# A change to a kernel

A Trainium2 kernel in raw Bass. Each change is traced through the code before it is run; then its result is given, and at the end why.

## The inputs

From the reference program:

~~~python
D_MODEL = 1024
BATCH = 1
SEQ = 512
DEPTH = 1
N_HEADS = 16
HEAD_DIM = 64
N_KV = 4
GROUP = N_HEADS // N_KV
ROPE_DIM = HEAD_DIM // 4
ROPE_THETA = 500000.0
CMP_BLOCK = 32
CMP_STRIDE = 16
CMP_HIDDEN = 4 * HEAD_DIM
SEL_BLOCK = 64
SEL_TOPK = 16
WINDOW = 512
Q_BLOCK = 128
CONV_DIM = D_MODEL
CONV_WIDTH = 31
D_FF = ((8 * D_MODEL // 3 + 255) // 256) * 256
EPS = 1e-6
SPLIT_SIZES = [N_HEADS * HEAD_DIM] + [N_KV * HEAD_DIM] * 6 + [3 * N_HEADS, CONV_DIM, CONV_DIM, D_MODEL, D_MODEL]
IN_COLS = sum(SPLIT_SIZES)
_first_inputs = first_inputs
_narrow_inputs = first_inputs
POOL_WINDOWS = (2, 4, 8, 16)
N_POOL_GROUPS = 4
POOL_WIDTH = D_MODEL // 2
POOL_GROUP = POOL_WIDTH // N_POOL_GROUPS
POOL_OUT_GROUP = D_MODEL // N_POOL_GROUPS
DN_HEADS = 8
DN_HEAD_DIM = 128
DN_WIDTH = DN_HEADS * DN_HEAD_DIM
CONV_K = 4
CHUNK = 64
D_FF_2 = 4 * D_MODEL
PLE_DIM = 256
LN_EPS = 1e-5
RMS_EPS = 1e-6
L2_EPS = 1e-6
DEEPNORM_ALPHA = (2.0 * DEPTH) ** 0.25
QKV_WIDTH = 3 * DN_WIDTH
def setup_inputs(seed=0):
    out = dict(first_inputs(seed))
    for name, value in second_inputs(seed + 1).items():
        if name != "x":
            out[name + "_2"] = value
    for name, value in third_inputs(seed + 2).items():
        if name != "x":
            out[name + "_3"] = value
    return out
def setup_inputs(seed=0):
    import zlib
    import numpy as np
    out = dict(_drawn_inputs(seed))
    spreads = {}
    factors = {'g_mix_3': 2.69, 'g_pe_3': 19.821, 'sinks_3': 4.763, 'rel_bias_3': 4.497}
    for name, (base, spread) in spreads.items():
        noise = np.random.default_rng([zlib.crc32(name.encode()), seed]).standard_normal(out[name].shape)
        drawn = base * np.exp(spread * noise) if base else spread * noise
        out[name] = __import__('jax').numpy.asarray(drawn.astype(out[name].dtype))
    for name, factor in factors.items():
        out[name] = (out[name] * factor).astype(out[name].dtype)
    return out
~~~

## The kernel

This version passes the check below. Parts that the changes do not touch are left out, as marked.

~~~python
import math
from contextlib import ExitStack
import numpy as np
import concourse.bass as bass
from concourse import mybir
F32 = mybir.dt.float32
F32R = mybir.dt.float32r
I32 = mybir.dt.int32
ALU = mybir.AluOpType
ACT = mybir.ActivationFunctionType
AX = mybir.AxisListType
P = 128
S = 512
D = 1024
KT = D // P
TT = S // P
NH, DH, NKV = 16, 64, 4
GROUP = NH // NKV
TAPS = 31
ROPED = [12, 13, 10, 11, 8, 9, 0, 1, 2, 3, 4, 5, 6, 7]
SWAPS = ((2, 3, 4), (5, 6, 7), (8, 9), (10, 11), (12, 13))
NCMP = 31
# ... lines 23 to 35 left out
    first, count, n = {}, {}, 0
# ... lines 37 to 41 left out
def places(*named):
    at, n = {}, 0
    for name, k in named:
        at[name] = n
        n += k
    return at, n
COLS = {
# ... lines 49 to 54 left out
CONSTS = {
# ... lines 56 to 64 left out
def constants():
    c = np.zeros((3, P, N_CONSTS), np.float32)
    def put(block, name, a):
        a = np.asarray(a, np.float32).reshape(P, -1)
        at = CONSTS[block][0][name]
# ... lines 70 to 85 left out
    first = (m % 2 == 1) & (k == m - 1)
# ... lines 87 to 99 left out
def build(nc, t, out, blocks=(1, 2, 3)):
    ctx = ExitStack()
    FIRST, COUNT, LAST, n_units = plan(blocks)
    with ctx:
        def sb(name, shape, dt=F32):
            return ctx.enter_context(nc.sbuf_tensor(name, shape, dt))
        def sem(name):
            return ctx.enter_context(nc.semaphore(name))
        psum = ctx.enter_context(nc.psum_tensor("bank", [P, 8 * 512], F32))
        bank = [psum[:, 512 * i:512 * i + 512] for i in range(8)]
# ... lines 110 to 112 left out
        X = sb("X", [P, KT, S])
        with nc.sbuf_tensor("act_f", [P, 4 * KT * S], F32) as act_f:
# ... lines 115 to 122 stand in the diff
        cst = sb("cst", [P, N_CONSTS])
# ... lines 124 to 130 stand in the diff
            return cols[:, bass.ds(COLS[block][0][name] + i, n)]
        def const(block, name, n=1, i=0):
# ... lines 133 to 145 stand in the diff
            at[0] += n
            assert at[0] <= BIG, at[0]
            return big[:, a:a + n]
# ... lines 149 to 165 stand in the diff
        CW2V = region(2 * DH).rearrange("p (c d) -> p c d", c=2)
        CST = region(4)
        CMP_FACTOR = region(8).rearrange("p (b q) -> p b q", b=2)
        MX = region(16).rearrange("p (b k) -> p b k", b=2)
        SUMS = region(8).rearrange("p (b k) -> p b k", b=4)
        FACTOR = region(2)
        HID = stat.rearrange("p a t -> p (a t)")[:, 0:4 * 124].rearrange("p (m c n) -> p m c n", m=2, c=2)
        at[0] = 0
        PAD = 3
        QKV = region(24 * (S + PAD)).rearrange("p (c t) -> p c t", t=S + PAD)
# ... lines 176 to 181 left out
        U_POOL = region(4 * (S + 16)).rearrange("p (c t) -> p c t", t=S + 16)
        WIN = region(2 * (S + 16)).rearrange("p (c t) -> p c t", t=S + 16)
        BA = region(TT * 16).rearrange("p (q c) -> p q c", q=TT)
        at[0] = after_heads
# ... lines 186 to 190 left out
        UM, ATT, KG = ([tile4(), tile4()] for _ in range(3))
        VNEW, RHS, ST = region(P), region(P), region(P)
        XM, EG = stat[:, 0].rearrange("p (q n) -> p q n", q=TT), stat[:, 1]
        VB = tmp[:, 2:4].rearrange("p b (q n) -> p b q n", q=TT)
        spare = act_f[:, 2 * KT * S:].rearrange("p (b c t) -> p b c t", b=2, t=S)[:, :, 4:8]
# ... lines 196 to 202 stand in the diff
        BIAS = region(8 * 256).rearrange("p (h n) -> p h n", h=8)
        LS = region(8 * S).rearrange("p (b a t) -> p b a t", b=2, a=TT)
        BIAS_T = LS[:, 1].rearrange("p a t -> p (a t)").rearrange("p (h n) -> p h n", h=8)
        SC = region(2 * S).rearrange("p (b n k) -> p b n k", b=2, n=2)
        P3 = SC.rearrange("p b n k -> p b (n k)")
        PTB = region(S).rearrange("p (n k) -> p n k", n=2)
        SW = region(16).rearrange("p (x b n) -> p x b n", x=4, b=2)
# ... lines 210 to 220 left out
        params_in, consts_in = sem("params_in"), sem("consts_in")
        x_in = sem("x_in")
        w_loaded = [sem("w_loaded_even"), sem("w_loaded_odd")]
        w_hi_ready, w_lo_ready = sem("w_hi_ready"), sem("w_lo_ready")
        mm_done = sem("mm_done")
        act_read, dve_read = sem("act_read"), sem("dve_read")
        sq_ready, sq_summed, mean_ready = sem("sq_ready"), sem("sq_summed"), sem("mean_ready")
        sq_added, x_summed = sem("sq_added"), sem("x_summed")
        var_ready, rstd_ready, centered = sem("var_ready"), sem("rstd_ready"), sem("centered")
        full_made, hi_made, lo_made = sem("full_made"), sem("hi_made"), sem("lo_made")
# ... lines 231 to 243 stand in the diff
        sw_qk, sw_kept, sw_neg, sw_exp, sw_scaled, sw_tr, sw_pt, sw_pv, masks_made_3, later_added, pads_zero_3, gates_open = (
            sem(n) for n in ("sw_qk", "sw_kept", "sw_neg", "sw_exp", "sw_scaled", "sw_tr", "sw_pt", "sw_pv", "masks_made_3",
                             "later_added", "pads_zero_3", "gates_open"))
        rel_in, rel_fill, bias_sum, bias_kept, bias_out, bias_in, kb_in, bias_turned, bias_placed = (
            sem(n) for n in ("rel_in", "rel_fill", "bias_sum", "bias_kept", "bias_out", "bias_in", "kb_in",
                             "bias_turned", "bias_placed"))
        pooled_mm, z_gate, gated_2, relu_made, p_in, x_added = (
            sem(n) for n in ("pooled_mm", "z_gate", "gated_2", "relu_made", "p_in", "x_added"))
        rope_sin, o_read, normed = sem("rope_sin"), sem("o_read"), sem("normed")
        masks_made = sem("masks_made")
        gate_scaled, proj_done, proj_kept = sem("gate_scaled"), sem("proj_done"), sem("proj_kept")
        tok_tr, tok_kept = sem("tok_tr"), sem("tok_kept")
        chunk_ready = sem("chunk_ready")
        window_step, pooled, conv4_tap, conv4_done, silu_done, pool_scaled = (
            sem(n) for n in ("window_step", "pooled", "conv4_tap", "conv4_done", "silu_done", "pool_scaled"))
        l2_sq, l2_sum, lr_done = (sem(n) for n in ("l2_sq", "l2_sum", "lr_done"))
        beta_made, sp_in, sp_log, dec_ready, gc_sum, gc_kept, rows_made, rows_tr, rows_kept, decays, rows_out = (
            sem(n) for n in ("beta_made", "sp_in", "sp_log", "dec_ready", "gc_sum", "gc_kept", "rows_made", "rows_tr", "rows_kept",
                             "decays", "rows_out"))
        rows_in = [sem("rows_in_even"), sem("rows_in_odd")]
# ... lines 264 to 279 left out
        def _(sp):
# ... lines 281 to 288 left out
        def _(pool):
# ... lines 290 to 299 left out
            def decay_arguments(h):
                rows = RB[:, h % 2].rearrange("p x (q n) -> p x q n", q=TT)
# ... lines 302 to 318 left out
            else:
                heads, end = FIRST["pool_w"], FIRST["pool_w"] + 18
# ... lines 321 to 346 left out
        def _(a):
            c = Count()
            def link(ins):
                ins.then_inc(act_step, 1)
                a.wait_ge(act_step, c.add("step"))
# ... lines 352 to 361 left out
            def split_hi(U, u):
                a.wait_ge(w_loaded[u], (U - u) * 8 + 16)
                a.wait_ge(mm_done, U - 1)
                a.copy(w_hi[:, u].rearrange("p k n -> p (k n)"), raw[:, u]).then_inc(w_hi_ready, 1)
# ... lines 366 to 495 left out
            def block_1():
# ... lines 497 to 504 left out
                a.activation(COS, COS, ACT.Sin, bias=const(1, "half_pi"), scale=-1.0).then_inc(rope_table, 1)
                gated("conv_gate", ACT.Sigmoid)
                def keep_qk(i, u, U, s):
                    a.wait_ge(mm_done, U + 1)
                    a.copy(QK[:, bass.ds(2 * i + u, 1), :].rearrange("p a t -> p (a t)"), bank[s][:]).then_inc(act_read, 1)
                loop("qk", keep_qk)
                c.add("read", 16)
                def pairs_of_positions():
                    a.wait_ge(roped, 2)
                    for m in range(2):
                        for g in range(NKV):
# ... lines 516 to 527 stand in the diff
                tables(SILU)
                for k in range(8):
                    U = FIRST["compress"] + k
                    split_hi(U + 1, (U + 1) % 2)
                    if k % 2:
# ... lines 533 to 547 stand in the diff
                a.wait_ge(blocks_made, 4)
                def keep_gate(p, at):
                    a.wait_ge(mm_done, FA + p + 1)
# ... lines 551 to 556 stand in the diff
                    tables(SILU)
                    for k in range(first, end):
                        a.wait_ge(centered, base + KT + k + 1)
                        if k >= 2:
                            a.wait_ge(lo_made, KT + k - 1)
                        a.activation(tmp[:, k % 2], Z_OUT[:, k], ACT.Silu, bias=col(1, "conv_nb", k),
                                     scale=col(1, "conv_ng", k)).then_inc(full_made, 1)
                def exps(n):
                    b, kw = n % 2, (n % 4 + 1) * P
                    a.wait_ge(neg_ready, n + 1)
                    if n >= 2:
                        a.wait_ge(tr_done, n - 1)
# ... lines 569 to 575 stand in the diff
                    a.wait_ge(tr_done, n + 1)
                    if n >= 2:
                        a.wait_ge(pv_done, n - 1)
                    kw = (qt + 1) * P
                    for j in range(2):
                        a.copy(PT[:, n % 2, j, 0:kw], bank[6 * j][:, 0:kw]).then_inc(pt_act, 1)
                    if qt == 0:
                        a.copy(PCT[:, h % 2, 0:3 * P], bank[0][:, P:4 * P])
                        a.copy(PCT[:, h % 2, 3 * P:4 * P], bank[6][:, P:2 * P]).then_inc(c_kept, 1)
                def compressed_exp(h):
                    a.wait_ge(c_shifted, h + 1)
                    a.activation(PC[:, :, 0:NCMP], PC[:, :, 0:NCMP], ACT.Exp, scale=0.125).then_inc(c_exp, 1)
                compressed_exp(0)
                for n in range(NH * TT + 1):
# ... lines 590 to 593 left out
                    if n % 8 == 2 and n // 8 < 6:
                        split_hi(FA + 3 + n // 8, (FA + 3 + n // 8) % 2)
# ... lines 596 to 598 left out
                        keep_pt(n - 1)
                a.wait_ge(lo_made, KT)
# ... lines 601 to 617 stand in the diff
                    if k == 7:
                        silus(4, 8, base)
                c.add("centered", 2 * KT)
                c.add("read", 8)
                def residual_back(i, u, U, s):
                    if u == 1:
                        a.wait_ge(merged, 2 * i + 1)
                        a.dma_start(X[:, bass.ds(2 * i, 1), :], t["x"][:, bass.ds(2 * i, 1), :]).then_inc(x_back, 16)
                loop("conv_out", residual_back)
                a.wait_ge(merged, 8)
                a.dma_start(X[:, 1:KT:2], t["x"][:, 1:KT:2]).then_inc(x_back, 16)
# ... lines 629 to 647 left out
            def block_2():
# ... lines 649 to 677 left out
                for k in range(24):
# ... lines 679 to 684 left out
                    if k == 22:
                        tables(LOG_EXP)
                        a.wait_ge(l2_sum, 16)
                        a.activation(HT[:, 5:7].rearrange("p x q h -> p (x q h)"), bank[5][:, 0:64], ACT.Ln,
                                     bias=const(2, "eps")).then_inc(lr_done, 1)
# ... lines 690 to 708 left out
                def decay(h):
                    a.wait_ge(rb_masked, h + 1)
                    to = RB[:, h % 2, 0:2].rearrange("p x t -> p (x t)")
# ... lines 712 to 833 left out
            def block_3():
# ... lines 835 to 847 left out
                for k in range(12):
# ... lines 849 to 851 left out
                    if 4 <= k < 8:
                        for h in range(2):
                            rows = slice(h * DH, h * DH + DH)
# ... lines 855 to 864 left out
                for g in range(2):
                    rows = slice(g * DH, g * DH + DH)
# ... lines 867 to 899 left out
                def window_pt(w):
# ... lines 901 to 903 left out
                    lo = P if w % 2 == 0 else 0
# ... lines 905 to 955 left out
        def _(v):
            c = Count()
            def link(ins):
                ins.then_inc(dve_step, 1)
                v.wait_ge(dve_step, c.add("step"))
# ... lines 961 to 1061 left out
            def scaled_operands(name, dst):
                first, n = FIRST[name], COUNT[name] // 2
                reads, used, made = c["act_read"], c["dve_read"], c["made"]
                with v.Fori(0, n) as i:
                    v.wait_ge(mm_done, first + 2 * i + 1)
                    v.tensor_tensor(tmp[:, 2], bank[first % 2][:], stat[:, 1], ALU.mult).then_inc(gate_scaled, 1)
                    v.wait_ge(mm_done, first + 2 * i + 2)
                    v.wait_ge(lo_made, made + i)
                    v.tensor_tensor(tmp[:, 3], bank[(first + 1) % 2][:], stat[:, 1], ALU.mult).then_inc(dve_read, 1)
# ... lines 1071 to 1074 left out
                    hi = HI[dst][:, bass.ds(i, 1), :].rearrange("p a t -> p (a t)")
                    lo = LO[dst][:, bass.ds(i, 1), :].rearrange("p a t -> p (a t)")
                    v.tensor_copy(hi, tmp[:, 3]).then_inc(hi_made, 1)
                    v.wait_ge(hi_made, made + i + 1)
                    v.tensor_tensor(lo, tmp[:, 3], hi.bitcast(F32), ALU.subtract).then_inc(lo_made, 1)
                c.add("act_read", n)
                c.add("dve_read", n)
                c.add("full", n)
# ... lines 1083 to 1089 stand in the diff
                link(v.tensor_copy(ang, tmp[:, 3].bitcast(I32)))
                link(v.tensor_scalar(ang, ang, const(1, "freq"), None, ALU.mult))
                link(v.tensor_scalar(turns, ang, 1.0 / (2 * np.pi), None, ALU.mult))
# ... lines 1093 to 1105 left out
                def conv_taps(first, end, acc_of):
                    for n in range(first, end):
                        i, j, b = n // (2 * TAPS), n % (2 * TAPS) // 2, n % 2
                        k = 2 * i + b
                        src, acc, w = Z[:, k, j:j + S], acc_of(b), col(1, "conv_w", TAPS * k + j)
                        if j:
                            v.wait_ge(conv_tap, 2 * (TAPS - 1) * i + 2 * j + b - 1)
                        else:
                            v.wait_ge(dve_read, k + 1)
                            if i:
                                v.wait_ge(conv_done, 2 * i + b - 1)
                        if j == 0:
                            v.tensor_scalar(acc, src, w, col(1, "conv_b", k), ALU.mult, ALU.add).then_inc(conv_tap, 1)
                        elif j < TAPS - 1:
# ... lines 1120 to 1126 stand in the diff
                    if i == 1:
                        v.wait_ge(pad_cleared, 1)
                    if 1 <= i < KT - 1:
                        conv_taps(PER_GATE * (i - 1), PER_GATE * i, in_psum)
                c.add("dve_read", 8)
                conv_taps(PER_GATE * (KT - 2), EARLY, in_psum)
                v.wait_ge(rope_table, 3)
                link(v.tensor_scalar(SIN, SIN, const(1, "rope_s"), None, ALU.mult))
                def blocks_with_positions(m):
                    full = tmp[:, 2:4].rearrange("p a t -> p (a t)")[:, 0:8 * 124]
                    v.wait_ge(pair_keys_in, 16 * 16)
                    for half in range(2):
# ... lines 1139 to 1145 left out
                        hi = HI[B].rearrange("p c t -> p (c t)")[:, at_c:at_c + 8 * 124]
                        lo = LO[B].rearrange("p c t -> p (c t)")[:, at_c:at_c + 8 * 124]
                        link(v.tensor_copy(hi, full))
                        v.tensor_tensor(lo, full, hi.bitcast(F32), ALU.subtract).then_inc(blocks_made, 1)
                        v.wait_ge(blocks_made, 2 * m + half + 1)
                for k, chunk in enumerate(ROPED):
                    v.wait_ge(swapped, k + 1)
                    v.tensor_tensor(tmp[:, k % 2], bank[2 + k % 2][:], SIN, ALU.mult).then_inc(rope_sin, 1)
                    link(v.tensor_tensor(QK[:, chunk], QK[:, chunk], COS, ALU.mult))
                    v.wait_ge(rope_sin, k + 1)
                    v.tensor_tensor(QK[:, chunk], QK[:, chunk], tmp[:, k % 2], ALU.add).then_inc(roped, 1)
                    if k == 7:
# ... lines 1158 to 1178 stand in the diff
                    o = bank[7][:, (n % 2) * 256:(n % 2) * 256 + 3 * DH].rearrange("p (x d) -> p x d", x=3)
                    to = O_TOK[:, h // 2 % 2, qt, (h % 2) * DH:(h % 2) * DH + DH]
                    v.wait_ge(exp_done, 2 * n + 2)
                    link(v.reciprocal(FACTOR, SUMS[:, n % 4, :]))
                    link(v.tensor_tensor(FACTOR, FACTOR, V_TOK[:, 4, qt, NH + h:h + 2 * NH + 1:NH], ALU.mult))
                    v.wait_ge(pv_done, n + 1)
                    link(v.tensor_scalar(to, o[:, 0], FACTOR[:, 0:1], None, ALU.mult))
                    link(v.scalar_tensor_tensor(to, o[:, 1], FACTOR[:, 1:2], to, ALU.mult, ALU.add))
                    v.scalar_tensor_tensor(to, o[:, 2], CMP_FACTOR[:, h % 2, qt:qt + 1], to, ALU.mult, ALU.add).then_inc(combined, 1)
                def per_row(x):
# ... lines 1189 to 1195 stand in the diff
                    v.tensor_tensor(PC[:, :, 0:NCMP], sc, per_row(CST), ALU.subtract).then_inc(c_shifted, 1)
                def compressed_sum(h):
                    to = CMP_FACTOR[:, h % 2]
                    v.wait_ge(c_exp, h + 1)
                    link(v.tensor_reduce(to, PC[:, :, 0:NCMP], AX.X, ALU.add))
                    link(v.reciprocal(to, to))
                    link(v.tensor_tensor(to, to, V_TOK[:, 4, :, h:h + 1].rearrange("p q a -> p (q a)"), ALU.mult))
                def keep_heads(hp):
                    v.wait_ge(o_turned, hp + 1)
                    v.tensor_copy(TURNED[:, hp], bank[3]).then_inc(o_read, 1)
                N = NH * TT
                v.wait_ge(pads_zero, 3)
                compressed_shift(0)
                for n in range(N + 3):
# ... lines 1210 to 1214 left out
                        compressed_sum(0)
                    if n % 4 == 2 and n // 4 + 1 < NH:
# ... lines 1217 to 1224 stand in the diff
                v.wait_ge(o_read, 8)
                v.wait_ge(conv_done, KT)
# ... lines 1227 to 1230 left out
                for k in range(KT):
                    v.tensor_tensor(Z_OUT[:, k], Z_OUT[:, k], stat[:, 1], ALU.mult).then_inc(centered, 1)
                split(KT, lambda k, to: None, B)
                v.wait_ge(act_read, reads + 8)
                v.wait_ge(attn_gate_open, 8)
                first, made, used = FIRST["conv_out"], c["made"], c["dve_read"]
                with v.Fori(0, 4) as i:
                    for u in range(2):
                        n = 2 * i + u
                        z = Z[:, bass.ds(n, 1), TAPS - 1:].rearrange("p a t -> p (a t)")
                        hi = HI[A][:, bass.ds(n, 1), :].rearrange("p a t -> p (a t)")
                        lo = LO[A][:, bass.ds(n, 1), :].rearrange("p a t -> p (a t)")
                        g = GA[:, bass.ds(n, 1), :].rearrange("p a t -> p (a t)")
                        v.tensor_tensor(g, g, TURNED[:, bass.ds(n, 1), :].rearrange("p a t -> p (a t)"), ALU.mult).then_inc(attn_gated, 1)
# ... lines 1245 to 1285 left out
            def squared_relu(name, dst, scaled=False):
# ... lines 1287 to 1289 left out
                with v.Fori(0, 4) as i:
                    for u in range(2):
# ... lines 1292 to 1306 left out
                        hi = HI[dst][:, bass.ds(n, 1), :].rearrange("p a t -> p (a t)")
                        lo = LO[dst][:, bass.ds(n, 1), :].rearrange("p a t -> p (a t)")
# ... lines 1309 to 1315 left out
            def block_2():
# ... lines 1317 to 1326 left out
                for g in range(4):
                    v.wait_ge(act_read, reads + g + 1)
                    src = U_POOL[:, g]
                    w = 1
                    for r in range(g + 1):
                        dst = WIN[:, r % 2]
                        link(v.tensor_tensor(dst[:, 16:], src[:, 16:], src[:, 16 - w:16 - w + S], ALU.add))
                        src, w = dst, 2 * w
# ... lines 1335 to 1357 left out
                def conv4(i):
                    v.wait_ge(act_read, reads + 5 + 2 * i + 2)
                    for j in range(4):
                        for b in range(2):
                            k = 2 * i + b
                            src = QKV[:, k, j:j + S]
# ... lines 1364 to 1489 left out
                with v.Fori(0, 4) as i:
                    for u in range(2):
# ... lines 1492 to 1494 left out
                        hi = HI[B][:, bass.ds(n, 1), :].rearrange("p a t -> p (a t)")
                        lo = LO[B][:, bass.ds(n, 1), :].rearrange("p a t -> p (a t)")
# ... lines 1497 to 1657 left out
        def _(pe):
# ... lines 1659 to 1666 left out
            def mean():
                pe.wait_ge(x_summed, c.add("x_summed", KT - 1))
                pe.matmul(bank[6][:], ones, stat[:, 0], start=True, stop=True).then_inc(mean_ready, 1)
# ... lines 1670 to 1754 left out
            def block_1():
# ... lines 1756 to 1769 left out
                for k in range(8):
# ... lines 1771 to 1774 left out
                    for kt in range(KT):
                        at_c = 2048 * m + (8 * half + kt) * 124
                        hi = HI[B].rearrange("p c t -> p (c t)")[:, at_c:at_c + 124]
                        lo = LO[B].rearrange("p c t -> p (c t)")[:, at_c:at_c + 124]
# ... lines 1779 to 1786 left out
                for g in range(NKV):
                    for mt in range(2):
                        ins = pe.matmul(bank[7][0:NCMP, g * DH:(g + 1) * DH], HID[:, 1, mt, g * NCMP:(g + 1) * NCMP], CW2V[:, mt],
                                        start=mt == 0, stop=mt == 1)
                ins.then_inc(cmp_sum, 1)
                FA = FIRST["attn_gate"]
                banks_free()
                for p in range(2):
                    unit(FA + p, (FA + p) % 2, A)
# ... lines 1796 to 1824 stand in the diff
                    if k == 0:
                        pe.wait_ge(w_lo_ready, U + 1)
# ... lines 1827 to 1830 left out
                def transposes(n):
                    h, qt, b = n // 4, n % 4, n % 2
# ... lines 1833 to 1835 left out
                    if qt == 0:
                        pe.wait_ge(c_exp, h + 1)
                        for q in range(TT):
                            to = bank[0][:, P + q * P:2 * P + q * P] if q < 3 else bank[6][:, P:2 * P]
# ... lines 1840 to 1846 left out
                def values(n):
                    h, qt, b = n // 4, n % 4, n % 2
# ... lines 1849 to 1851 left out
                    if n:
                        pe.wait_ge(combined, n)
                    o = bank[7][:, b * 256:b * 256 + 3 * DH].rearrange("p (x d) -> p x d", x=3)
                    for j in range(2):
                        for k in range(qt + 1):
                            pe.matmul(o[:, j], PT[:, b, j, k * P:k * P + P],
                                      V_TOK[:, 2 * j + g // 2, k, (g % 2) * DH:(g % 2) * DH + DH], start=k == 0, stop=k == qt)
                    pe.matmul(o[:, 2], PCT[:, h % 2, qt * P:qt * P + P], VC_T[:, g * DH:(g + 1) * DH],
                              start=True, stop=True).then_inc(pv_done, 1)
                def turn_heads(hp):
                    pe.wait_ge(combined, 8 * hp + 8)
                    for q in range(TT):
                        ins = pe.transpose(bank[3][:, q * P:q * P + P], O_TOK[:, hp % 2, q], ident)
# ... lines 1865 to 1873 stand in the diff
                    if n < N:
                        scores(n)
# ... lines 1876 to 1883 left out
                    if n >= 2:
                        values(n - 2)
# ... lines 1886 to 1898 stand in the diff
                single("attn_out", dve_read, A, fresh=True)
                for q in range(3):
# ... lines 1901 to 1952 left out
            def block_2():
# ... lines 1954 to 1958 left out
                def length_squares(k):
                    pe.wait_ge(l2_sq, k + 1)
                    for q in range(TT):
                        at = k // 8 * 32 + q * 8 + k % 8
# ... lines 1963 to 2134 left out
            def block_3():
# ... lines 2136 to 2161 left out
                def suffix(m):
# ... lines 2163 to 2165 left out
                    ins = pe.matmul(o[:, 0:w], const(3, "minus_sum", 128), LS[:, h % 2, st, 0:w], start=False, stop=st == 3,
                                    skip_group_check=True)
# ... lines 2168 to 2173 left out
                def values(m):
# ... lines 2175 to 2178 left out
                    pe.matmul(bank[5][:, st * P:], VP[:, h, st], tmp[:, m % 4, 0:S - P * st], start=m % 8 == 0, stop=m % 8 == 7,
                              skip_group_check=True).then_inc(pv3_done, 1)
# ... lines 2181 to 2282 left out
    q, kc, vc, ks, vs, kw, vw, ng, ua, ub, ga, gc = [units(w[:, a:b]) for a, b in zip(edges[:-1], edges[1:])]
# ... lines 2284 to 2314 left out
        at = COLS[block][0][name] + i
# ... lines 2316 to 2368 left out
~~~

## The check

Each version is built for the chip and then run in the instruction-level simulator with its race detector on. The run must end, and the outputs must be finite and agree with the reference within bounds. A version can fail by a data race, a semaphore race, a deadlock, NaN or inf, wrong values, a read of memory that it has not written, or a refusal by the build. The simulator fills memory that was never written with NaN and refuses most reads of bytes that still belong to an earlier tile.

## Change 1, to the kernel above

~~~diff
--- before.py
+++ after.py
@@ -115,8 +115,9 @@
             pass
         act = sb("act", [P, 2, 2, KT, S], F32R)
         BIG = 21616
-        MASKS = 2 * P + TT * NCMP
-        with nc.sbuf_tensor("mask_r", [P, MASKS + 4 * S], F32R) as mask_r:
+        NC2 = NCMP + 1
+        MASKS = 3 * P + TT * NC2 + 2 * NKV * NC2
+        with nc.sbuf_tensor("big_r", [P, BIG], F32R) as big_r:
             pass
         big = sb("big", [P, BIG])
         cols = sb("cols", [P, N_COLS])
@@ -124,7 +125,7 @@
         tmp = sb("tmp", [P, 4, S])
         stat = sb("stat", [P, 2, S])
         HI, LO = (act[:, 0, 0], act[:, 1, 0]), (act[:, 0, 1], act[:, 1, 1])
-        EMB = mask_r[:, MASKS:].rearrange("p (x c t) -> p x c t", x=2, t=S)
+        EMB = big_r[:, 2 * P:2 * P + 4 * S].rearrange("p (x c t) -> p x c t", x=2, t=S)
         HI, LO = HI + (EMB[:, 0],), LO + (EMB[:, 1],)
         A, B, E = 0, 1, 2
         def col(block, name, i=0, n=1):
@@ -133,13 +134,19 @@
             at = CONSTS[block][0][name] + i
             return cst[:, at:at + n]
         ident, ones = const(1, "ident", 128), const(1, "ones", 128)
-        IDENT_R, CAUSAL_R, CMP_MASK_R = mask_r[:, 0:P], mask_r[:, P:2 * P], mask_r[:, 2 * P:MASKS]
-        def keys_padded(branch, parity, g):
-            return act[:, 1, branch, 4 * parity + g].bitcast(F32)
+        IDENT_R, CAUSAL_R, CAUSAL_2R = big_r[:, 0:P], big_r[:, P:2 * P], big_r[:, P:3 * P]
+        CMP_MASK_R = big_r[:, 3 * P:3 * P + TT * NC2]
+        KC_R = big_r[:, 3 * P + TT * NC2:MASKS].rearrange("p (x g n) -> p x g n", x=2, g=NKV)
+        KEYS = act[:, 1].rearrange("p x c t -> p (x c t)").rearrange("p (g x n) -> p g x n", g=NKV, x=2)
+        def key_half(g, x, branch, half):
+            return KEYS[half * DH:half * DH + DH, g, x].rearrange("p (k j c) -> p k j c", j=2, c=P)[:, :, branch]
         def score_tile(n):
             kw = (n % 4 + 1) * P
-            step = kw if kw <= 256 else 512
-            return psum[:, 1024 + 1024 * (n % 2):][:, 0:2 * step].rearrange("p (j k) -> p j k", j=2)[:, :, 0:kw]
+            return psum[:, 1024 + 1024 * (n % 2):][:, 0:2 * kw]
+        def score_branches(n):
+            return score_tile(n).rearrange("p (k j c) -> p j k c", j=2, c=P)
+        def by_tile(x):
+            return x.rearrange("p (k c) -> p k c", c=P)
         at = [MASKS]
         def region(n):
             a = at[0]
@@ -149,17 +156,23 @@
         ZW = S + TAPS - 1
         Z = region(KT * ZW).rearrange("p (c t) -> p c t", t=ZW)
         Z_OUT = Z[:, :, TAPS - 1:]
+        QUERIES = big_r[:, at[0]:at[0] + 16 * S].rearrange("p (h t) -> p h t", t=S)
         QK = region(16 * S).rearrange("p (c t) -> p c t", t=S)
         V_TOK = region(5 * TT * P).rearrange("p (u t f) -> p u t f", u=5, t=TT)
         GA = X
-        TURNED = QK[:, 8:16]
+        TURNED = QK[:, 0:8]
+        Q_RAW, K_RAW = X[:, 3], X[:, 4:8]
+        def query_parts(h):
+            p, o = (h % 2) * DH, (1 - h % 2) * DH
+            return QUERIES[p:p + DH, h], QUERIES[o:o + DH, h], (Q_RAW if h < 2 else QK[:, h // 2])[p:p + DH]
+        def key_raw(g, branch):
+            return by_tile(K_RAW[(g % 2) * DH:(g % 2) * DH + DH, 2 * branch + g // 2])
         SCR = region(4 * S)
         COS, SIN = SCR[:, 0:S], SCR[:, S:2 * S]
-        CONV_GATE = QK[:, 0:8]
+        CONV_GATE = QK[:, 8:16]
         PT = SCR.rearrange("p (b a t) -> p b a t", b=2, a=2)
         PC = region(TT * P).rearrange("p (q n) -> p q n", q=TT)
         PCT = region(2 * S).rearrange("p (b n) -> p b n", b=2)
-        KC_PADDED = region(2 * NKV * NCMP).rearrange("p (b n) -> p b n", b=2)
         VC_T = region(NKV * DH)
         O_TOK = region(2 * S).rearrange("p (b q n) -> p b q n", b=2, q=TT)
         CW2K = region(2 * P).rearrange("p (c d) -> p c d", c=2)
@@ -196,7 +209,7 @@
         RB, QG = spare[:, :, 0:3], spare[:, :, 3]
         ROWS = RB[:, 1]
         head_rows = nc.dram_tensor("head_rows", (8, 3, S), F32, kind="Internal").ap() if 2 in blocks else None
-        at[0] = MASKS
+        at[0] = 2 * P
         QA, QB = (region(4 * S).rearrange("p (c t) -> p c t", t=S) for _ in range(2))
         VP = region(8 * TT * P).rearrange("p (h t f) -> p h t f", h=8, t=TT)
         VW = region(4 * TT * P).rearrange("p (x t f) -> p x t f", x=4, t=TT)
@@ -231,13 +244,15 @@
         dve_step, act_step = sem("dve_step"), sem("act_step")
         pad_cleared, conv_tap, conv_done = sem("pad_cleared"), sem("conv_tap"), sem("conv_done")
         rope_table, swapped, roped = sem("rope_table"), sem("swapped"), sem("roped")
-        pair_keys_in, keys_in, x_back, out_stored = sem("pair_keys_in"), sem("keys_in"), sem("x_back"), sem("out_stored")
+        pair_keys_in, x_back, out_stored = sem("pair_keys_in"), sem("x_back"), sem("out_stored")
         blocks_made, hidden_sum, hidden_ready, cmp_sum, cmp_ready = (
             sem("blocks_made"), sem("hidden_sum"), sem("hidden_ready"), sem("cmp_sum"), sem("cmp_ready"))
         qk_done, neg_ready, exp_done, tr_done, pt_act, pv_done, merged = (
             sem(n) for n in ("qk_done", "neg_ready", "exp_done", "tr_done", "pt_act", "pv_done", "merged"))
-        pads_zero, keys_zero, combined, o_turned, attn_gate_open, attn_gated = (
-            sem(n) for n in ("pads_zero", "keys_zero", "combined", "o_turned", "attn_gate_open", "attn_gated"))
+        pads_zero, combined, o_turned, attn_gate_open, attn_gated = (
+            sem(n) for n in ("pads_zero", "combined", "o_turned", "attn_gate_open", "attn_gated"))
+        raw_kept, q_hi_made, q_lo_made, k_hi_made, k_lo_made, kc_hi_made = (
+            sem(n) for n in ("raw_kept", "q_hi_made", "q_lo_made", "k_hi_made", "k_lo_made", "kc_hi_made"))
         c_scores, c_shifted, c_exp, c_kept = (sem(n) for n in ("c_scores", "c_shifted", "c_exp", "c_kept"))
         z_ready, sp_ready, l_ready, suffixed, a_ready, pv3_done, y_kept = (
             sem(n) for n in ("z_ready", "sp_ready", "l_ready", "suffixed", "a_ready", "pv3_done", "y_kept"))
@@ -516,12 +531,18 @@
                             src = QK[(g % 2) * DH:(g % 2) * DH + DH, 12 + 2 * m + g // 2, :]
                             a.dma_start(X[0:DH, 4 * m + g, :], src).then_inc(pair_keys_in, 16)
                             a.dma_start(X[DH:P, 4 * m + g, 0:S - 1], src[:, 1:S]).then_inc(pair_keys_in, 16)
-                def keys_in_halves():
-                    for branch, chunk in ((0, 8), (1, 10)):
-                        for parity in range(2):
-                            for odd in range(2):
-                                to = act[parity * DH:parity * DH + DH, 1, branch, 4 * parity + odd:4 * parity + 4:2].bitcast(F32)
-                                a.dma_start(to, QK[odd * DH:odd * DH + DH, chunk:chunk + 2, :]).then_inc(keys_in, 16)
+                def query_high(c):
+                    a.wait_ge(raw_kept, 2)
+                    if c <= 3:
+                        a.wait_ge(q_lo_made, min(8 - 2 * c, 7))
+                    for h in (2 * c, 2 * c + 1):
+                        hi, _, raw_q = query_parts(h)
+                        ins = a.copy(hi, raw_q)
+                    ins.then_inc(q_hi_made, 1)
+                def keys_high(g):
+                    for j in range(2):
+                        for half in range(2):
+                            a.copy(key_half(g, 0, j, half), key_raw(g, j)).then_inc(k_hi_made, 1)
                 tables(SIGMOID)
                 token_major("token_major", 5, lambda k: [(V_TOK[:, k], slice(0, P))],
                             lambda k: ACT.Sigmoid if k == 4 else ACT.Copy, lambda k: pairs_of_positions() if k == 0 else None)
@@ -533,15 +554,11 @@
                         m, mt = k // 4, k // 2 % 2
                         a.wait_ge(mm_done, U + 1)
                         a.activation(HID[:, m, mt], bank[2 + k // 2][:, 0:124], ACT.Silu).then_inc(hidden_ready, 1)
-                a.wait_ge(mm_done, FIRST["attn_gate"])
-                keys_in_halves()
+                    query_high(7 - k)
                 tables(LOG_EXP)
                 a.wait_ge(pads_zero, 3)
                 a.wait_ge(cmp_sum, 1)
-                for half in range(2):
-                    rows = slice(half * DH, half * DH + DH)
-                    ins = a.copy(KC_PADDED[rows, half], bank[6][rows, 0:124])
-                ins.then_inc(cmp_ready, 1)
+                a.copy(KC_R[:, 0, :, 0:NCMP], bank[6][:, 0:124].rearrange("p (g n) -> p g n", g=NKV)).then_inc(kc_hi_made, 1)
                 a.wait_ge(cmp_sum, 2)
                 a.copy(VC_T[0:NCMP, :], bank[7][0:NCMP, 0:NKV * DH]).then_inc(cmp_ready, 1)
                 FA = FIRST["attn_gate"]
@@ -551,6 +568,8 @@
                     a.copy(GA[:, p], at).then_inc(act_read, 1)
                 for p in range(2):
                     split_hi(FA + p + 1, (FA + p + 1) % 2)
+                    keys_high(2 * p)
+                    keys_high(2 * p + 1)
                     keep_gate(p, bank[(FA + p) % 2])
                 c.add("read", 8)
                 def silus(first, end, base):
@@ -569,7 +588,7 @@
                     if n >= 4:
                         a.wait_ge(combined, n - 3)
                     for j in range(2):
-                        a.activation(tmp[:, 2 * b + j, 0:kw], score_tile(n)[:, j], ACT.Exp, bias=MX[:, b, 2 + j:3 + j],
+                        a.activation(by_tile(tmp[:, 2 * b + j, 0:kw]), score_branches(n)[:, j], ACT.Exp, bias=MX[:, b, 2 + j:3 + j],
                                      scale=0.125, accum_out=SUMS[:, n % 4, j:j + 1]).then_inc(exp_done, 1)
                 def keep_pt(n):
                     h, qt = n // 4, n % 4
@@ -601,17 +620,19 @@
                 base = c["centered"]
                 for k in range(8):
                     U = FIRST["conv_merge_gate"] + k
-                    split_hi(U + 1, (U + 1) % 2)
-                    if k < 4:
-                        for j in (2 * k, 2 * k + 1):
+                    if k != 5:
+                        split_hi(U + 1, (U + 1) % 2)
+                    a.wait_ge(mm_done, U + 1)
+                    a.activation(CONV_GATE[:, k], bank[U % 2][:], ACT.Sigmoid).then_inc(act_read, 1)
+                    if k < 2:
+                        for j in range(4 * k, 4 * k + 4):
+                            a.activation(GA[:, j], GA[:, j], ACT.Sigmoid).then_inc(attn_gate_open, 1)
+                    if 1 <= k <= 3:
+                        for j in ((0, 1), (2, 3, 4), (5, 6, 7))[k - 1]:
                             a.wait_ge(centered, base + j + 1)
                             square(tmp[:, j % 2], Z_OUT[:, j])
-                    a.wait_ge(mm_done, U + 1)
-                    a.activation(CONV_GATE[:, k], bank[U % 2][:], ACT.Sigmoid).then_inc(act_read, 1)
-                    if k < 4:
-                        for j in (2 * k, 2 * k + 1):
-                            a.activation(GA[:, j], GA[:, j], ACT.Sigmoid).then_inc(attn_gate_open, 1)
                     if k == 4:
+                        split_hi(U + 2, U % 2)
                         rstd()
                     if k == 5:
                         silus(0, 4, base)
@@ -1083,7 +1104,7 @@
                 c.add("made", n)
             def block_1():
                 v.memset(PC, 0.0).then_inc(pads_zero, 1)
-                v.memset(KC_PADDED, 0.0).then_inc(pads_zero, 1)
+                v.memset(big[:, 3 * P:MASKS], 0.0).then_inc(pads_zero, 1)
                 v.memset(VC_T, 0.0).then_inc(pads_zero, 1)
                 v.wait_ge(params_in, c.add("params", 16 * 5))
                 ang, turns = tmp[:, 2], SIN
@@ -1120,7 +1141,18 @@
                             v.scalar_tensor_tensor(acc, src, w, acc, ALU.mult, ALU.add).then_inc(conv_tap, 1)
                         else:
                             v.scalar_tensor_tensor(src, src, w, acc, ALU.mult, ALU.add).then_inc(conv_done, 1)
-                in_psum, in_sbuf = (lambda b: bank[4 + b][:]), (lambda b: stat[:, b])
+                in_psum = lambda b: bank[4 + b][:]
+                def last_taps(k, first, end, acc):
+                    for j in range(first, end):
+                        src, w = Z[:, k, j:j + S], col(1, "conv_w", TAPS * k + j)
+                        if j:
+                            v.wait_ge(conv_tap, (TAPS - 1) * k + j)
+                        if j == 0:
+                            v.tensor_scalar(acc, src, w, col(1, "conv_b", k), ALU.mult, ALU.add).then_inc(conv_tap, 1)
+                        elif j < TAPS - 1:
+                            v.scalar_tensor_tensor(acc, src, w, acc, ALU.mult, ALU.add).then_inc(conv_tap, 1)
+                        else:
+                            v.scalar_tensor_tensor(src, src, w, acc, ALU.mult, ALU.add).then_inc(conv_done, 1)
                 EARLY, PER_GATE = KT * TAPS * 3 // 4, 13
                 for i in range(KT):
                     conv_gate(i)
@@ -1158,21 +1190,38 @@
                         blocks_with_positions(0)
                     if k == 11:
                         blocks_with_positions(1)
+                v.tensor_copy(K_RAW, QK[:, 8:12]).then_inc(raw_kept, 1)
+                v.tensor_copy(Q_RAW, QK[:, 0]).then_inc(raw_kept, 1)
+                v.wait_ge(raw_kept, 2)
+                for i in range(8):
+                    v.wait_ge(q_hi_made, i + 1)
+                    for h in (14 - 2 * i, 15 - 2 * i):
+                        hi, lo, raw_q = query_parts(h)
+                        ins = v.tensor_tensor(lo, raw_q, hi.bitcast(F32), ALU.subtract)
+                    ins.then_inc(q_lo_made, 1)
+                last_taps(KT - 2, 0, TAPS, tmp[:, 0])
                 v.wait_ge(tok_kept, 5)
                 for q in range(TT):
                     link(v.tensor_scalar(V_TOK[:, 4, q, 0:NH], V_TOK[:, 4, q, 0:NH], const(1, "cmp_valid", 1, q), None, ALU.mult))
-                for dst, name, width in ((IDENT_R, "ident", P), (CAUSAL_R, "causal", P), (CMP_MASK_R, "cmp_mask", TT * NCMP)):
-                    v.tensor_copy(dst, const(1, name, width)).then_inc(masks_made, 1)
-                v.wait_ge(mm_done, FIRST["attn_gate"])
-                for parity in range(2):
-                    rows = slice((1 - parity) * DH, (1 - parity) * DH + DH)
-                    v.memset(act[rows, 1, :, 4 * parity:4 * parity + 4].bitcast(F32), 0.0).then_inc(keys_zero, 1)
+                for dst, name, width in ((IDENT_R, "ident", P), (CAUSAL_R, "causal", P), (CAUSAL_2R[:, P:], "causal", P),
+                                         (CMP_MASK_R.rearrange("p (q n) -> p q n", q=TT)[:, :, 0:NCMP], "cmp_mask", TT * NCMP)):
+                    src = const(1, name, width)
+                    v.tensor_copy(dst, src if width == P else src.rearrange("p (q n) -> p q n", q=TT)).then_inc(masks_made, 1)
+                v.wait_ge(kc_hi_made, 1)
+                v.tensor_tensor(KC_R[:, 1, :, 0:NCMP], bank[6][:, 0:124].rearrange("p (g n) -> p g n", g=NKV),
+                                KC_R[:, 0, :, 0:NCMP].bitcast(F32), ALU.subtract).then_inc(cmp_ready, 1)
+                for g in range(NKV):
+                    for j in range(2):
+                        for half in range(2):
+                            own = key_half(g, 0, j, g % 2).bitcast(F32)
+                            v.wait_ge(k_hi_made, 4 * g + 2 * j + 2)
+                            v.tensor_tensor(key_half(g, 1, j, half), key_raw(g, j), own, ALU.subtract).then_inc(k_lo_made, 1)
                 gates_before = c["act_read"] + 8 + 16 + 5
                 reads = gates_before + 8
                 def maxima(n):
                     b = n % 2
                     v.wait_ge(qk_done, n + 1)
-                    link(v.tensor_reduce(MX[:, b, 0:2], score_tile(n), AX.X, ALU.max))
+                    link(v.tensor_reduce(MX[:, b, 0:2], score_branches(n), AX.XY, ALU.max))
                     v.tensor_scalar(MX[:, b, 2:4], MX[:, b, 0:2], -0.125, None, ALU.mult).then_inc(neg_ready, 1)
                 def combine(n):
                     h, qt = n // 4, n % 4
@@ -1189,7 +1238,7 @@
                     return x.unsqueeze(2).to_broadcast([P, TT, NCMP])
                 def compressed_shift(h):
                     v.wait_ge(c_scores, h + 1)
-                    sc = bank[5][:, 0:TT * NCMP].rearrange("p (q n) -> p q n", q=TT)
+                    sc = bank[5][:, 0:TT * NC2].rearrange("p (q n) -> p q n", q=TT)[:, :, 0:NCMP]
                     link(v.tensor_reduce(CST, sc, AX.X, ALU.max))
                     if h:
                         v.wait_ge(tr_done, 4 * h - 3)
@@ -1217,8 +1266,8 @@
                         compressed_shift(n // 4 + 1)
                     if n % 4 == 3 and n // 4 + 1 < NH:
                         compressed_sum(n // 4 + 1)
-                    if n < KT * TAPS - EARLY:
-                        conv_taps(EARLY + n, EARLY + n + 1, in_sbuf)
+                    if n < TAPS:
+                        last_taps(KT - 1, n, n + 1, stat[:, 1])
                     if n >= 13 and (n - 13) % 8 == 0:
                         keep_heads((n - 13) // 8)
                 keep_heads(7)
@@ -1796,29 +1845,31 @@
                 pe.wait_ge(cmp_ready, 2)
                 def scores(n):
                     h, qt = n // 4, n % 4
-                    q = QK[:, h // 2, qt * P:qt * P + P]
-                    kw = (qt + 1) * P
+                    g, q = h // GROUP, QUERIES[:, h, qt * P:qt * P + P]
+                    n_cols = 2 * (qt + 1) * P
+                    if n % (4 * GROUP) == 0:
+                        pe.wait_ge(k_lo_made, 4 * g + 4)
                     if n >= 2:
                         pe.wait_ge(exp_done, 2 * n - 2)
                     if n % 8 == 6 and n >= 14:
                         pe.wait_ge(o_read, (n - 6) // 8)
                     if qt == 3 and h + 1 < NH:
                         pe.wait_ge(c_shifted, h + 2)
-                    for j in range(2):
-                        o = score_tile(n)[:, j]
-                        pe.matmul(o, q, keys_padded(j, h % 2, h // GROUP)[:, 0:kw], start=True, stop=False)
-                        ins = pe.matmul(o[:, kw - P:kw], IDENT_R, CAUSAL_R, start=False, stop=True)
-                    ins.then_inc(qk_done, 1)
+                    o = score_tile(n)
+                    for a in range(0, n_cols, S):
+                        e = min(a + S, n_cols)
+                        pe.matmul(o[:, a:e], q, KEYS[:, g, 0, a:e], start=True, stop=False)
+                        pe.matmul(o[:, a:e], q, KEYS[:, g, 1, a:e], start=False, stop=e < n_cols)
+                    pe.matmul(o[:, n_cols - 2 * P:], IDENT_R, CAUSAL_2R, start=False, stop=True).then_inc(qk_done, 1)
                 def compressed_scores(h):
                     g = h // GROUP
                     if h:
                         pe.wait_ge(c_shifted, h)
-                    pe.matmul(bank[5][:, 0:TT * NCMP], IDENT_R, CMP_MASK_R, start=True, stop=False,
-                              skip_group_check=True)
+                    pe.matmul(bank[5][:, 0:TT * NC2], IDENT_R, CMP_MASK_R, start=True, stop=False, skip_group_check=True)
                     for qt in range(TT):
-                        ins = pe.matmul(bank[5][:, qt * NCMP:(qt + 1) * NCMP], QK[:, h // 2, qt * P:qt * P + P],
-                                        KC_PADDED[:, h % 2, g * NCMP:(g + 1) * NCMP], start=False, stop=qt == TT - 1,
-                                        skip_group_check=True)
+                        for x in range(2):
+                            ins = pe.matmul(bank[5][:, qt * NC2:(qt + 1) * NC2], QUERIES[:, h, qt * P:qt * P + P], KC_R[:, x, g],
+                                            start=False, stop=qt == TT - 1 and x == 1, skip_group_check=True)
                     ins.then_inc(c_scores, 1)
                 def gate_filler(i):
                     U, k = FA + 2 + i // KT, i % KT
@@ -1865,9 +1916,8 @@
                     ins.then_inc(o_turned, 1)
                 pe.wait_ge(act_read, c["act_read"] + 2)
                 pe.wait_ge(tok_kept, 5)
-                pe.wait_ge(masks_made, 3)
-                pe.wait_ge(keys_zero, 2)
-                pe.wait_ge(keys_in, 16 * 8)
+                pe.wait_ge(masks_made, 4)
+                pe.wait_ge(q_lo_made, 8)
                 N = NH * TT
                 compressed_scores(0)
                 for n in range(N + 2):
@@ -1886,13 +1936,14 @@
                 turn_heads(7)
                 c.add("act_read", 8)
                 pe.wait_ge(o_read, 8)
-                mean()
                 for k in range(KT):
                     U = FIRST["conv_merge_gate"] + k
                     if k:
                         pe.wait_ge(act_read, c["act_read"] + k - 1)
                     unit(U, U % 2, A)
-                    if k == 3:
+                    if k == 1:
+                        mean()
+                    if k == 4:
                         sum_squares()
                 c.add("act_read", KT)
                 single("conv_out", dve_read, B, fresh=True)
~~~

### Trace

1. Hunks in order.
 - `mask_r` becomes `big_r` [P, BIG] F32R over `big`; MASKS grows; EMB moves to 256.
 - KEYS, KC_R, `key_half` and a packed score tile in banks 2-5 appear.
 - QUERIES aliases QK. TURNED and CONV_GATE swap halves. Q_RAW and K_RAW lie in X.
 - Block 3's regions start at 256.
 - Semaphores: `keys_in` and `keys_zero` go; `raw_kept`, `q_hi_made`, `q_lo_made`, `k_hi_made`, `k_lo_made`, `kc_hi_made` come.
 - Scalar engine: `query_high`, `keys_high`, KC_R high copy, exp view, new order of gates and squares.
 - Vector: memset range, `last_taps`, low parts, four mask copies, reduce over XY.
 - Tensor: scores from F32R parts, new waits, `mean()` after k=1, `sum_squares()` after k=4.

2. Space. NC2=32, so MASKS=384+128+256=768. Block 1: 768+4336 (Z)+8192 (QK)+2560+2048+512+1024+256+1024+256+128+38=21142, below 21616. QUERIES takes `at[0]` before QK's region, so both start at 5104. `big_r` is released before `big` is allocated, as `mask_r` was. In block 3, QA is 256..2304, exactly EMB; before, it was also exactly EMB. The masks at 0..256 stay outside.

3. Can the in-place query split destroy raw data? `query_high(c)` writes chunks 2c and 2c+1 and reads chunk c (Q_RAW for c=0). Order is c=7 down to 0; vector trip i handles c=7-i.
 - c=7 writes chunks 14 and 15. Their DMA readers are covered by `pair_keys_in` 256, which precedes `raw_kept` 2.
 - c=4 writes chunks 8 and 9, already copied to K_RAW.
 - c=3 writes 6 and 7 and waits `q_lo_made` 2: low parts of c=7,6 are done.
 - c=2 waits 4, for chunks 4,5. c=1 waits 6: raw 3 and 2 are trips 4 and 5.
 - c=0 waits 7: raw 1 is trip 6, and raw 0 sits in X[:,3].
 Vector writes the low halves only after `q_hi_made` i+1, so its writes follow the scalar engine's reads too. No raw chunk is lost.

4. Can these waits form a cycle? The scalar engine at compress k=0 waits `raw_kept`, which needs the 14 ropes. Those need `swapped` and the pair DMAs, issued in `token_major`, earlier on that engine. Vector trip i then waits `q_hi_made` i+1, and each needed low count belongs to a high part already made. The tensor engine's compress units wait on nothing new in the printed lines. No cycle.

5. X reuse. K_RAW is X[:,4:8], read earlier by `blocks_with_positions(1)` on vector; the copy follows on the same queue after its `blocks_made` wait. `keep_gate(0)` and `(1)` write X[:,0] and X[:,1] only. Later gates reach X[:,4:8] inside the attention loop, whose exps wait `neg_ready`. Vector gives that only after all 16 low key parts. Gates cannot overwrite live keys.

6. Do KEYS overwrite compress operands in act[:,1]? The removed wait was `mm_done` FIRST["attn_gate"]. `split_hi(FA + 1, ...)` waits `mm_done` FA just before `keys_high(0)`, so it still holds. `k_hi_made` gains 4 per g; vector waits 4g+2j+2, both halves of that branch. `scores` waits `k_lo_made` 4g+4: 4 at n=0, 16 at n=192. The zero-padding waits are no longer needed, because both partition halves are written.

7. Arithmetic. A head's high query is on half h%2 and its low query on the other; key high is on both, and key low on both. The two matmuls add (qh+ql)kh and (qh+ql)kl. Own high part and raw share partition half g%2, so the two-input vector instructions start in one quadrant. The K_RAW index 2*branch+g//2 matches chunks 8-9 and 10-11.

8. Score tile. Columns are 256, 512, 768, 1024 for qt 0..3. At qt=2 the chunks are [0:512] in bank 2 and [512:768] in bank 3; the mask covers [512:768]. At qt=3 it covers [768:1024]. `stop=e < n_cols` leaves just the last chunk open for the mask. The Trainium skill (PSUM page) says `first_mm` clears the whole bank's bits over the written quadrants; each chunk starts its own bank, and the mask does not start, so no sum is lost. Views [P,2,k,128] and tmp by tile agree, and XY gives [P,2]. Odd qt=3 still reaches bank 5 and keeps its `c_shifted` wait.

9. Compressed scores: does column 31 hold unwritten bytes? `v.memset(big[:, 3 * P:MASKS], 0.0)` zeros it in CMP_MASK_R and KC_R, before the mask copies, and the scalar engine waits `pads_zero` 3 before KC_R high. Vector reads bank 6 after `kc_hi_made`, so the two engines do not share the bank at once. `cmp_ready` reaches 2 from one scalar and one vector increment. CAUSAL_2R's second half is written by the fourth mask copy; tensor waits 4.

10. Conv. EARLY=186, so channels 0..5 finish with `conv_tap` 180. `last_taps(6)`: j=1 waits 181, j=30 waits 210. Channel 7: j=1 waits 211, and its last is at n=30. Its stat[:,1] accumulator was already used in this loop. Channel 6 uses tmp[:,0], and exps write tmp only after `neg_ready`. No overlap appears.

11. TURNED in QK[:,0:8]: `keep_heads(hp)` waits `o_turned` hp+1, issued after heads up to 2hp+1 were scored; chunk hp holds head hp ≤ 2hp+1. CONV_GATE in chunks 8-15 is written after `mm_done` of a post-attention unit. Both are ordered.

12. Gate phase. Tensor runs units 0 and 1, then `mean()`. The scalar engine splits units 1 and 2 and reads gates 0 and 1 before it waits `centered`, so unit 1 is not held. Squares finish at k=3; `sum_squares()` follows unit 4, whose high part was split at k=3. At k=4 unit 6 is split after `mm_done` FIRST+5, so w_hi slot 1 is free; k=5 skips, keeping one split each. The vector engine's adds and the body of `square` are left out; no cycle shows in printed lines.

13. The riskiest new access is the in-place query split, closed by `a.wait_ge(q_lo_made, min(8 - 2 * c, 7))` and `v.wait_ge(q_hi_made, i + 1)`. The remaining doubt is the unprinted pool order and the builder's treatment of F32R aliases. The forecast is a pass.

Verdict before the run: it passes the check (chance of passing: 79 in 100).

### Result

The version read memory that it had not written, or went out of bounds.

~~~text
RuntimeError: Attempt to read data for sbuf tensor big_r (id: 12) accessed memory that's potentially conflicting with
  - big (line 105, 
~~~

## Trying a fix

The message, cut after `line 105, `, refuses a read named `big_r` (id 12) because its bytes conflict with `big`; 105 is likely the `sb` helper's line. Step 9 counts the padding as written, but `v.memset(big[:, 3 * P:MASKS], 0.0)` writes it under the name `big`. The mask copy and the `KC_R` copies then write columns 0 to 30 of each 32-column group through `big_r`; column 31 stays with `big`. `compressed_scores(0)` reads all 128 columns of `CMP_MASK_R`, then whole `KC_R` groups. The new memset line set this off. The zeros must be written through `big_r`. Copying zeros from `PC` keeps the F32-to-F32R `tensor_copy` form of the mask copies. Elsewhere, each `QUERIES` chunk is written through `big_r` on both partition halves before its reads.

~~~diff
--- before.py
+++ after.py
@@ -1105,5 +1105,7 @@
             def block_1():
                 v.memset(PC, 0.0).then_inc(pads_zero, 1)
-                v.memset(big[:, 3 * P:MASKS], 0.0).then_inc(pads_zero, 1)
+                v.wait_ge(pads_zero, 1)
+                v.tensor_copy(big_r[:, 3 * P:MASKS], PC.rearrange("p q n -> p (q n)")[:, 0:MASKS - 3 * P]).then_inc(pads_zero, 1)
+                v.wait_ge(pads_zero, 2)
                 v.memset(VC_T, 0.0).then_inc(pads_zero, 1)
                 v.wait_ge(params_in, c.add("params", 16 * 5))
~~~

The copy makes `big_r` the last writer of columns 384 to 767, including every column 31. Its source is 384 of the 512 zeroed `PC` columns, read after `pads_zero` 1; the wait for 2 orders the later mask copies. The total stays at 3, so the other waits hold, and `PC` is next written after `pads_zero` 3. A second fault in attention or the reordered gates, hidden so far, is the main risk. Chance of passing: 77 in 100.

The patched version passed the check.

The run confirms the cause and the whole patched version in the simulator; it was not run on a chip. The same zeros reach the same bytes, so the data is unchanged and the patch only quiets the check. It adds two waits on the vector queue and a read of `PC`. Two statements need correcting: the low `KC_R` part is an `ALU.subtract`, and vector reads `hi.bitcast(F32)` before that `QUERIES` chunk's low half is written.

## Why change 1 failed

The deciding rule comes from the check's message and the passing run: in the simulator, for most reads, bytes read under one tensor name must have been last written under that name, even at equal addresses. Before the change, `mask_r` held an unpadded mask written wholly under its name, and `KC_PADDED` stayed under `big` throughout.

By the code a chip would already find zeros there, ordered by `pads_zero` 3, `kc_hi_made` and `cmp_ready` 2.

The trace in hindsight. Step 9 went wrong. It asked whether column 31 holds unwritten bytes and answered with the claim that the memset "zeros it in CMP_MASK_R and KC_R". It compared addresses and order but not the tensor name.

The printed code showed the mismatch: `CMP_MASK_R` and `KC_R` are slices of `big_r`, while every other printed block 1 writer of them stops at `0:NCMP`. The stated check refuses most reads of bytes that still belong to an earlier tile.

Step 2 noted that `big_r` and `big` share storage but did not carry this to the padding. Step 13 named the query split as the riskiest access and left F32R aliases as a vague doubt; the patched version passed with that split untouched.

Step 6 has one wrong number: `N = NH * TT` is 64, so `k_lo_made` 16 is awaited at n=48, not at n=192; the wait itself is right. Step 9 also misplaces a write: the second half of `CAUSAL_2R` is the third mask copy, and the fourth writes `CMP_MASK_R`; the wait for `masks_made` 4 covers both.

To carry over. When a change reads a buffer that is one of two allocations over the same bytes, list the last writer of each column, pad columns included, by tensor name, and compare it with the name under which that column is read.
